# A change to a kernel

A Trainium2 kernel in Tile. Each change is traced through the code before it is run; then its result is given, and at the end why.

## The inputs

From the reference program:

~~~python
D_MODEL = 1024
BATCH = 1
SEQ = 512
DEPTH = 4
N_MIXERS = 3
GRID_W = 64
EPS = 1e-6
CONV_WIDTH = 31
NAT_HEADS = 16
NAT_HEAD_DIM = D_MODEL // NAT_HEADS
NAT_MAX_KH = 8
NAT_KW = 16
RET_HEADS = 4
RET_KEY_DIM = D_MODEL // RET_HEADS
RET_VAL_DIM = 2 * RET_KEY_DIM
RET_CHUNK = 128
RET_ROPE_BASE = 10000.0
FFN_DIM = ((8 * D_MODEL // 3 + 127) // 128) * 128
FFN_CONV_WIDTH = 3
N_CONV_LAYERS = (DEPTH + 2) // 3
N_NAT_LAYERS = (DEPTH + 1) // 3
N_RET_LAYERS = DEPTH // 3
kernel_name = 'hybrid_conv_nat_retention_encoder'
_drawn_inputs = setup_inputs
def setup_inputs(seed: int = 0) -> dict:
    key = jax.random.key(seed)
    ks = iter(jax.random.split(key, 32))
    f32 = jnp.float32
    D = D_MODEL
    def nrm(shape, scale):
        return jax.random.normal(next(ks), shape, f32) * scale
    def gain(shape):
        return 1.0 + nrm(shape, 0.02)
    ret_in = 2 * RET_HEADS * RET_KEY_DIM + 2 * RET_HEADS * RET_VAL_DIM
    hv = RET_HEADS * RET_VAL_DIM
    decay_base = 5.0 + jnp.arange(RET_HEADS, dtype=f32)
    return {
        'x': nrm((BATCH, SEQ, D), 1.0),
        'norm1_g': gain((DEPTH, D)),
        'norm2_g': gain((DEPTH, D)),
        'conv_w_in': nrm((N_CONV_LAYERS, D, 2 * D), D ** -0.5),
        'conv_b_in': nrm((N_CONV_LAYERS, 2 * D), 0.02),
        'conv_dw_w': nrm((N_CONV_LAYERS, CONV_WIDTH, D), CONV_WIDTH ** -0.5),
        'conv_dw_b': nrm((N_CONV_LAYERS, D), 0.02),
        'conv_ln_g': gain((N_CONV_LAYERS, D)),
        'conv_ln_b': nrm((N_CONV_LAYERS, D), 0.02),
        'conv_w_out': nrm((N_CONV_LAYERS, D, D), D ** -0.5),
        'nat_w_qkv': nrm((N_NAT_LAYERS, D, 3 * D), D ** -0.5),
        'nat_q_norm_g': gain((N_NAT_LAYERS, NAT_HEAD_DIM)),
        'nat_k_norm_g': gain((N_NAT_LAYERS, NAT_HEAD_DIM)),
        'nat_rpb': nrm((N_NAT_LAYERS, NAT_HEADS, 2 * NAT_MAX_KH - 1, 2 * NAT_KW - 1), 0.02),
        'nat_w_out': nrm((N_NAT_LAYERS, D, D), D ** -0.5),
        'ret_w_in': nrm((N_RET_LAYERS, D, ret_in), D ** -0.5),
        'ret_log2_inv_decay': decay_base[None, None, :] + nrm((N_RET_LAYERS, 2, RET_HEADS), 0.1),
        'ret_gn_g': gain((N_RET_LAYERS, hv)),
        'ret_w_out': nrm((N_RET_LAYERS, hv, D), hv ** -0.5),
        'ffn_w_up': nrm((DEPTH, D, 2 * FFN_DIM), D ** -0.5),
        'ffn_dw_w': nrm((DEPTH, FFN_CONV_WIDTH, 2 * FFN_DIM), FFN_CONV_WIDTH ** -0.5),
        'ffn_dw_b': nrm((DEPTH, 2 * FFN_DIM), 0.02),
        'ffn_w_down': nrm((DEPTH, FFN_DIM, D), FFN_DIM ** -0.5),
    }
def setup_inputs(seed=0):
    import zlib
    import numpy as np
    out = dict(_drawn_inputs(seed))
    spreads = {}
    factors = {'nat_q_norm_g': 8.0, 'nat_k_norm_g': 8.0, 'nat_rpb': 8.0, 'ret_gn_g': 6.624}
    for name, (base, spread) in spreads.items():
        noise = np.random.default_rng([zlib.crc32(name.encode()), seed]).standard_normal(out[name].shape)
        drawn = base * np.exp(spread * noise) if base else spread * noise
        out[name] = __import__('jax').numpy.asarray(drawn.astype(out[name].dtype))
    for name, factor in factors.items():
        out[name] = (out[name] * factor).astype(out[name].dtype)
    return out
~~~

## The kernel

This version passes the check below. Parts that the changes do not touch are left out, as marked.

~~~python
from contextlib import ExitStack, contextmanager
import concourse.bass as bass
import concourse.tile as tile
from concourse import mybir
from concourse.masks import make_identity
from concourse._compat import with_exitstack
F32 = mybir.dt.float32
F32R = mybir.dt.float32r
I32 = mybir.dt.int32
AF = mybir.ActivationFunctionType
ALU = mybir.AluOpType
AX = mybir.AxisListType
MUL, ADD, SUB = ALU.mult, ALU.add, ALU.subtract
PSUM = bass.MemoryType.PSUM
P = 128
T = 512
D = 1024
KD = D // P
DEPTH = 4
EPS = 1e-6
CW = 31
FT = 22
FC = 3
NH = 16
HD = 64
RH = 4
DTAB = 896
COLS = {}
_n = 0
for _name, _w in (
    ("n1g", 32), ("n2g", 32), ("cbin", 32), ("clg", 16), ("clb", 16), ("qg", 1), ("kg", 1), ("gng", 16), ("logd", 8),
    ("fdw", 4 * 44 * FC), ("fdb", 4 * 44), ("cwd", 2 * CW), ("cbd", 2),
):
    COLS[_name] = _n
    _n += _w
NPAR = _n
STAGES = None
PRE = True
HV = {0: (0, 256), 2: (256, 512), 4: (512, 1024)}
PF = (0,)
S2 = (2, 4, 2, 2)
GS = 2
NQK = 1
RW = "tile"
SH = 4
PH = 8
NQ = T // PH
QL = NQ + 4
SLOTS = ((1, 0, 0, 8), (0, 128, 0, 7), (4, 240, 1, 7), (2, 352, 0, 8), (3, 480, 0, 8))
GW = 608
NPS = (3, 5)
NTMP = 3
NE = 3
NO = 6
NBM = 2
NORM = "D"
NORDER = "p0 a0 p1 a1 p2 w0 a2 p3 a3 w12 w3".split()
NRAW = 2
HPO = 100000
NQZ = 2
BNG = ((0, 16, 16), (16, 28, 24), (28, 30, 30), (30, 31, 31), (31, 32, 32))
NWARM = 13
CD = 6
CORDER = (CD, 0, 1, 2, 3, 4, 5, 7)
CTAPS = (0, 3, 5, 5, 5, 5, 5, 3, 0, 0)
PARTS = ((0, 4), (4, 8))
PART_COL = (0, 2048)
REST = 16
SLOT_H = 4
NT_FFN = 7
NWS = 3
SCALED = (5, 7, 5, 5)
UPS = ((10, 12, 18, 19), (11, 13, 18, 19), (10, 12, 18, 19), (10, 12, 18, 19))
COMBO = (4, 5, 6, 7)
ACC = tuple(n for n in range(3, 2 * FT, 2) if n // 2 not in (8, 9, 16, 17))
@with_exitstack
def tile_trunk(
    ctx: ExitStack,
    tc: tile.TileContext,
    xT, par, cos, sin, nmask, rel,
    cw_in, cdw, cdb, cw_out, nat_qkv, rpb, nat_out,
    ret_qk, ret_v, ret_g, ret_out, f_up, f_us, f_down, f_rest,
    out,
):
    nc = tc.nc
    const = ctx.enter_context(tc.tile_pool(name="const", bufs=1))
    wraw = ctx.enter_context(tc.tile_pool(name="wraw", bufs=NRAW))
    whi = ctx.enter_context(tc.tile_pool(name="whi", bufs=3))
    wlo = ctx.enter_context(tc.tile_pool(name="wlo", bufs=3))
    small = ctx.enter_context(tc.tile_pool(name="small", bufs=6))
    uid = [0]
    def nm(s):
        uid[0] += 1
        return f"{s}{uid[0]}"
    cur = {}
    def stage_pools(st, tmps, na, nb):
        cur["t"] = st.enter_context(tc.tile_pool(name=nm("tmp"), bufs=tmps, reuse_waits=RW))
        cur["a"] = st.enter_context(tc.tile_pool(name=nm("psa"), bufs=na, space=PSUM, reuse_waits=RW))
        cur["b"] = cur["a"] if nb == 0 else st.enter_context(
            tc.tile_pool(name=nm("psb"), bufs=nb, space=PSUM, reuse_waits=RW))
    psa, psb = "a", "b"
    def bank(which):
        return cur[which].tile([P, T], F32, tag="ps", name=nm("ps"))
    def t512(dt=F32):
        return cur["t"].tile([P, T], dt, tag="t", name=nm("t"))
    def sm(w, dt=F32):
        if w <= 4:
            return small.tile([P, 4], dt, tag="s4", name=nm("sm"), bufs=24)[:, :w]
        if w <= 8:
            return small.tile([P, 8], dt, tag="s8", name=nm("sm"), bufs=8)[:, :w]
        return small.tile([P, 16], dt, tag="s16", name=nm("sm"), bufs=16)[:, :w]
    ident = const.tile([P, P], F32, tag="ident", name="ident")
    make_identity(nc, ident)
    zero = const.tile([P, 1], F32, tag="zero", name="zero")
    nc.vector.memset(zero, 0.0)
    epst = const.tile([P, 1], F32, tag="eps", name="epst")
    nc.vector.memset(epst, EPS)
    x = [const.tile([P, T], F32, tag=f"x{k}", name=f"x{k}") for k in range(KD)]
    xhi = [const.tile([P, T], F32R, tag=f"xh{k}", name=f"xh{k}") for k in range(KD)]
    xlo = [const.tile([P, T], F32R, tag=f"xl{k}", name=f"xl{k}") for k in range(KD)]
    pt = const.tile([P, NPAR], F32, tag="par", name="par")
    png = const.tile([P, 64], F32, tag="png", name="png")
    nc.scalar.dma_start(png, par[:, :64])
    def pc(name, i=0, w=1):
        c = COLS[name] + i
        if c < 64:
            return png[:, c:c + w]
        return pt[:, c:c + w]
    rstd_bc = const.tile([P, T], F32, tag="rbc", name="rstd_bc")
    sqacc = const.tile([P, T], F32, tag="sqacc", name="sqacc")
    rstd_col = const.tile([P, 4], F32, tag="rcol", name="rstd_col")
    def hp():
        return tc.high_priority(None if HPO < 0 else HPO) if HPO else ExitStack()
    def load_raw(src, n):
        raw = wraw.tile([P, D], F32, tag="wr", name=nm("wr"))
        state["load"] = nc.sync.dma_start(raw[:, :n], src)
        return raw
    def load_w(src, n, eng=nc.vector):
        return split_w(load_raw(src, n), n, eng)
    def split_w(raw, n, eng):
        hi = whi.tile([P, D], F32R, tag="wh", name=nm("wh"))
        lo = wlo.tile([P, D], F32R, tag="wl", name=nm("wl"))
        nc.scalar.copy(hi[:, :n], raw[:, :n])
        eng.tensor_tensor(lo[:, :n], raw[:, :n], hi[:, :n].bitcast(F32), SUB)
        return hi, lo
    def load_w_acc(src, n):
        raw = load_raw(src, n)
        hi = whi.tile([P, D], F32R, tag="wh", name=nm("wh"))
        lo = wlo.tile([P, D], F32R, tag="wl", name=nm("wl"))
        nc.scalar.copy(hi[:, :n], raw[:, :n])
        nc.scalar.activation(lo[:, :n], raw[:, :n], AF.Copy, scale=-1.0)
        nc.gpsimd.dma_start(lo[:, :n], src.bitcast(F32R), accum_op=ADD)
        return hi, lo
    def mm3(o, wh, wl, ah, al, first, last, free=False):
        nc.tensor.matmul(o, wh, ah, start=first, stop=False, skip_group_check=free)
        nc.tensor.matmul(o, wh, al, start=False, stop=False, skip_group_check=free)
        nc.tensor.matmul(o, wl, ah, start=False, stop=last, skip_group_check=free)
    def mm3s(o, wh, wl, ah, al, first, last):
        nc.tensor.matmul(o, ah, wh, start=first, stop=False)
        nc.tensor.matmul(o, ah, wl, start=False, stop=False)
        nc.tensor.matmul(o, al, wh, start=False, stop=last)
    def split(src, hi, lo, n=None):
        state["cast"] = nc.scalar.copy(hi, src)
        return nc.vector.tensor_tensor(lo, src, hi.bitcast(F32), SUB)
# ... lines 165 to 177 left out
    def rsqrt_act(var, w):
        v, q, y, a, r = sm(w), sm(w), sm(w), sm(w), sm(w)
        nc.vector.tensor_scalar(v, var, EPS, None, ADD)
        nc.scalar.activation(q, var, AF.Sqrt, bias=epst)
        state["sqrt"] = nc.scalar.activation(sm(1), q[:, :1], AF.Silu)
        nc.vector.reciprocal(y, q)
        nc.vector.scalar_tensor_tensor(a, y, -0.5, y, MUL, MUL)
        nc.vector.tensor_tensor(a, a, v, MUL)
        nc.vector.scalar_tensor_tensor(r, a, 1.5, y, ADD, MUL)
        return r
    def colsum(acc, ps):
        for b in range(4):
            nc.tensor.transpose(ps[:, b * P:(b + 1) * P], acc[:, b * P:(b + 1) * P], ident)
        c = sm(4)
        nc.vector.tensor_reduce(c, ps.rearrange("p (b f) -> p b f", b=4), AX.X, ADD)
        return c
    def bcast(col, ps):
        for b in range(4):
            nc.tensor.transpose(
                ps[:, b * P:(b + 1) * P], col[:, b:b + 1].broadcast_to([P, P]), ident)
    state = {"late": [], "squares": []}
    dram = ctx.enter_context(tc.tile_pool(name="dram", bufs=1, space=bass.MemoryType.DRAM))
    xd = [dram.tile([P, T], F32, tag=f"xd{k}", name=f"xd{k}") for k in range(KD)]
    @contextmanager
    def behind(*names):
        with ExitStack() as st:
            for n in names:
                st.enter_context(tc.issue_after(state[n].ins))
            yield
    def prep(k, gname, gi, perm=False, square=True, late=0):
        g = pc(gname, gi + k)
        src = x[k]
# ... lines 210 to 215 left out
        def low():
            nc.vector.scalar_tensor_tensor(ol, src, g, oh.bitcast(F32), MUL, SUB)
# ... lines 218 to 221 left out
        if late == 2:
            state["squares"].append(lambda: squares(k, src, perm, wait=True))
        elif square:
            squares(k, src, perm)
    def squares(k, src, perm=False, eng=None, wait=False):
        eng = eng or state.get("sq", nc.gpsimd)
        sq = t512() if k else sqacc
        nc.scalar.activation(sq.rearrange("p (c r) -> p r c", r=8) if perm else sq, src, AF.Square)
        if k == 0 and wait:
            state["wait"] = nc.gpsimd.tensor_copy(sm(1), xlo[KD - 1][:, :1].bitcast(F32))
        if k:
            with tc.issue_after(state["wait"].ins) if wait else ExitStack():
                eng.tensor_tensor(sqacc, sq, sqacc, ADD)
    def stats1(ps=None):
        ps = bank(psb) if ps is None else ps
        c = colsum(sqacc, ps)
        v = sm(4)
        nc.vector.tensor_scalar(v, c, 1.0 / D, EPS, MUL, ADD)
        r = rsqrt(v, 4)
        nc.vector.tensor_copy(rstd_col, r)
    def stats2(phased=None):
        ps = bank(psb)
        bcast(rstd_col, ps)
        nc.scalar.copy(rstd_bc, ps)
        if phased is not None:
            nc.scalar.copy(phased, ps.rearrange("p (q s) -> p s q", s=PH))
    def residual(k, ps, perm=False):
        if perm:
            state["res"] = nc.vector.tensor_tensor(
                x[k].rearrange("p (r c) -> p r c", r=8),
                ps.rearrange("p (c r) -> p r c", r=8),
                x[k].rearrange("p (r c) -> p r c", r=8), ADD)
        else:
            nc.vector.tensor_tensor(x[k], ps, x[k], ADD)
    def ffn(l, after):
        with ExitStack() as st:
            stage_pools(st, NT_FFN, 8, 0)
            hp = st.enter_context(tc.tile_pool(name=nm("ffn"), bufs=1, reuse_waits=RW))
            def up(n):
                c = n // 2 + FT * (n % 2)
                ps = bank(psa)
                acc = n in ACC
                wh, wl = load_w_acc(f_up[l, c], D) if acc else load_w(f_up[l, c], D)
                for k in range(KD):
                    s = slice(k * P, (k + 1) * P)
                    if acc:
                        nc.tensor.matmul(ps, wh[:, s], xhi[k], start=k == 0, stop=False)
                        nc.tensor.matmul(ps, wh[:, s], xlo[k], start=False, stop=False)
                    else:
                        mm3(ps, wh[:, s], wl[:, s], xhi[k], xlo[k], k == 0, k == KD - 1)
                for k in range(KD if acc else 0):
                    nc.tensor.matmul(ps, wl[:, k * P:(k + 1) * P], xhi[k], start=False, stop=k == KD - 1)
                if n == 3 and l == 1:
                    stats1(state["spare"])
                if n == S2[l]:
                    stats2()
                    scale_first()
                if n == SCALED[l] - 1:
                    scale_rest()
                return ps
            def scale_first():
                for k in range(KD):
                    nc.vector.scalar_tensor_tensor(
                        x[k], x[k], pc("n2g", l * 8 + k), rstd_bc, MUL, MUL)
            def scale_rest():
                for k in range(KD):
                    split(x[k], xhi[k], xlo[k])
            ch, cl = {}, {}
            def combos(p):
                e, o = x[2 * p], x[2 * p + 1]
                c = hp.tile([P, D], F32, tag="ws", name=nm("cx"), bufs=NWS)
                q = [c[:, i * 256:(i + 1) * 256] for i in range(4)]
                nc.vector.tensor_tensor(q[0], e[:, 256:], e[:, :256], SUB)
                nc.vector.tensor_tensor(q[1], o[:, :256], e[:, :256], SUB)
                nc.vector.scalar_tensor_tensor(q[2], o[:, :256], -1.0, q[0], MUL, SUB)
                nc.vector.scalar_tensor_tensor(q[3], q[2], -1.0, o[:, 256:], MUL, SUB)
                cl[p] = hp.tile([P, D], F32R, tag=f"cl{p}", name=nm("cl"))
                for k, h in ((2 * p, slice(0, T)), (2 * p + 1, slice(T, D))):
                    ch[k] = const.tile([P, T], F32R, tag=f"x{k}", name=nm("ch"))
                    split(c[:, h], ch[k], cl[p][:, h])
            def xblock(p, b):
                if b in (1, 2, 3):
                    k, c = 2 * p + (b > 1), slice(256 * (b % 2), 256 * (b % 2) + 256)
                    return xhi[k][:, c], xlo[k][:, c]
                i = {4: 0, 5: 1, 0: 2, 6: 3}[b]
                return (ch[2 * p + i // 2][:, i % 2 * 256:i % 2 * 256 + 256],
                        cl[p][:, i * 256:(i + 1) * 256])
            open_macro, ahead = [], {}
            def uprod(o, w, b, start, stop=True):
                for p in range(4):
                    s = slice(p * P, (p + 1) * P)
                    mm3(o, w[0][:, s], w[1][:, s], *xblock(p, b),
                        start and p == 0, stop and p == 3, True)
            def finish_up():
                if open_macro:
                    w, v, s12 = open_macro.pop()
                    uprod(v[:, :256], w["sg"], 2, False)
                    uprod(v[:, 256:], w["a12"], 3, True)
                    nc.vector.tensor_tensor(s12, v, s12, ADD)
            def up_macro(j):
                w = weights(*ahead.pop(j))
                xb, v = bank(psa), bank(psa)
                xc = xb[:, :256]
                s12, u2 = t512(), t512()
                uprod(xc, w["a11"], 1, True)
                nc.scalar.copy(s12[:, 256:], xc)
                uprod(v[:, 256:], w["a22"], 6, True)
                uprod(xc, w["s2"], 0, False)
                nc.scalar.copy(s12[:, :256], xc)
                uprod(v[:, :256], w["s1"], 4, True)
                uprod(xc, w["s3"], 5, False)
                finish_up()
# ... lines 334 to 339 left out
            def mid(j, pv, pg):
# ... lines 341 to 357 left out
                if j >= REST:
                    nc.vector.tensor_tensor(acc[0], acc[0], acc[1], MUL)
                    r = j - REST
                    if r % 3 == 0:
                        for h in "hl":
                            t = hp.tile([P, 7, 256], F32R, tag=f"H{h}{r // 3}", name=nm("H" + h))
# ... lines 364 to 368 left out
                if j % 2 == 0:
                    cur_f["F"] = hp.tile([P, 7, 256], F32, tag="F", name=nm("F"))
                F, b = cur_f["F"], 2 * (j % 2)
                nc.vector.tensor_tensor(F[:, b:b + 2, :].rearrange("p a b -> p (a b)"), acc[0], acc[1], MUL)
                if j % 2 == 0:
                    return
                nc.vector.tensor_tensor(
                    F[:, 4:6, :], F[:, 1:3, :], F[:, :1, :].broadcast_to([P, 2, 256]), SUB)
                nc.vector.scalar_tensor_tensor(F[:, 0, :], F[:, 2, :], -1.0, F[:, 4, :], MUL, SUB)
                nc.vector.scalar_tensor_tensor(F[:, 6, :], F[:, 0, :], -1.0, F[:, 3, :], MUL, SUB)
                hi = hp.tile([P, 7, 256], F32R, tag=f"Hh{p % SLOT_H}", name=nm("Hh"))
                lo = hp.tile([P, 7, 256], F32R, tag=f"Hl{p % SLOT_H}", name=nm("Hl"))
                split(F, hi, lo)
                H[p] = (hi, lo)
            def up_first():
                spare = bank(psa)
                pss, ws = [], []
                for n in range(2):
                    pss.append(bank(psa))
                    raw = load_raw(f_up[l, n * FT], D)
                    with behind("att") if l == 1 else ExitStack():
                        ws.append(split_w(raw, D, nc.gpsimd if n in PF and l != 1 else nc.vector))
                with tc.issue_after(state["res"].ins) if l == 1 else ExitStack():
                    while state["late"]:
                        state["late"].pop(0)()
                    while state["squares"]:
                        state["squares"].pop(0)()
                for k in range(KD):
                    s = slice(k * P, (k + 1) * P)
                    for ps, (wh, wl) in zip(pss, ws):
                        nc.tensor.matmul(ps, wh[:, s], xhi[k], start=k == 0, stop=False)
                        nc.tensor.matmul(ps, wl[:, s], xhi[k], start=False, stop=False)
                for k in range(KD):
                    s = slice(k * P, (k + 1) * P)
                    for ps, (wh, wl) in zip(pss, ws):
                        nc.tensor.matmul(ps, wh[:, s], xlo[k], start=False, stop=k == KD - 1)
                if l != 1:
                    stats1(spare)
                else:
                    state["spare"] = spare
                return pss
            def sums(src, gate=None):
                n = src.shape[-1] // 4
                r13 = hp.tile([P, D], F32, tag="ws", name=nm("ws"), bufs=NWS)
                sg = hp.tile([P, D], F32, tag="wq", name=nm("wq"))
                with tc.issue_after(gate.ins) if gate else ExitStack():
                    nc.sync.dma_start(
                        r13[:, :2 * n].rearrange("p (b n) -> p b n", b=2),
                        src[:, 2 * n:3 * n].unsqueeze(1).broadcast_to([P, 2, n]))
                    nc.gpsimd.dma_start(r13[:, :2 * n], src[:, :2 * n], accum_op=ADD)
                    nc.sync.dma_start(sg[:, n:2 * n], src[:, 3 * n:])
                return src, r13, sg
            def weights(src, r13, sg):
                n = src.shape[-1] // 4
                r1 = load_raw(src[:, :2 * n], 2 * n)
                w1 = split_w(r1, 2 * n, nc.vector)
                w13 = split_w(r13, 2 * n, nc.vector)
                r2 = r13[:, n:2 * n]
                nc.vector.tensor_tensor(r2, r2, r1[:, :n], ADD)
                h2 = hp.tile([P, T], F32R, tag="h2", name=nm("h2"))
                l2 = hp.tile([P, T], F32R, tag="l2", name=nm("l2"))
                split(r2, h2[:, :n], l2[:, :n])
                nc.vector.tensor_tensor(sg[:, :n], r2, sg[:, n:2 * n], ADD)
                h4 = hp.tile([P, D], F32R, tag="h4", name=nm("h4"))
                l4 = hp.tile([P, D], F32R, tag="l4", name=nm("l4"))
                split(sg[:, :2 * n], h4[:, :2 * n], l4[:, :2 * n])
                u = lambda w, b: (w[0][:, b * n:(b + 1) * n], w[1][:, b * n:(b + 1) * n])
                return {"a11": u(w1, 0), "a22": u(w1, 1), "s3": u(w13, 0), "s1": u(w13, 1),
                        "s2": u((h2, l2), 0), "sg": u((h4, l4), 0), "a12": u((h4, l4), 1)}
            def down_w(i, q, gate=None):
                p0, p1 = PARTS[q]
                c = PART_COL[q]
                return weights(*sums(f_down[l, i][:, c:c + 4 * (p1 - p0) * P], gate))
            def prod(o, w, q, b, start, stop=True, part=None):
                p0, p1 = PARTS[q]
                for p in part or range(p0, p1):
                    s = slice((p - p0) * P, (p - p0 + 1) * P)
                    hi, lo = H[p]
                    mm3(o, w[0][:, s], w[1][:, s], hi[:, b, :], lo[:, b, :],
                        start and p == p0, stop and p == p1 - 1, True)
            def down(q, first, late, filler):
                p0, p1 = PARTS[q]
                def finish(i, w, v, s12):
                    prod(v[:, :256], w["sg"], q, 2, False)
                    prod(v[:, 256:], w["a12"], q, 3, True)
                    nc.vector.tensor_tensor(s12, v, s12, ADD)
                    nc.gpsimd.dma_start(xd[2 * i + 1], s12, accum_op=ADD)
                prev = None
                for i in range(4):
                    w = down_w(i, q) if i else first
                    xb, v = bank(psa), bank(psa)
                    xc = xb[:, :256]
                    s12 = t512()
                    if i == 0:
                        prod(xc, w["a11"], q, 1, True, part=range(p0, p1 - 1))
                        prod(v[:, 256:], w["a22"], q, 6, True, part=range(p0, p1 - 1))
                    now = range(p1 - 1, p1) if i == 0 else None
                    prod(xc, w["a11"], q, 1, True, part=now)
                    nc.scalar.copy(s12[:, 256:], xc)
                    prod(v[:, 256:], w["a22"], q, 6, True, part=now)
                    prod(xc, w["s2"], q, 0, False)
                    nc.scalar.copy(s12[:, :256], xc)
                    prod(v[:, :256], w["s1"], q, 4, True)
                    prod(xc, w["s3"], q, 5, False)
                    u2 = t512()
                    nc.scalar.activation(u2.rearrange("p (h t) -> p h t", h=2),
                                         xc.unsqueeze(1).broadcast_to([P, 2, 256]), AF.Copy, scale=-1.0)
                    nc.vector.tensor_tensor(u2, u2, v, SUB)
                    nc.gpsimd.dma_start(xd[2 * i], u2, accum_op=ADD)
                    if prev:
                        finish(*prev)
                    prev = (i, w, v, s12)
                late()
                filler()
                finish(*prev)
            def down_rest():
                kn = FT - REST
                def term(ps, w, k, c=slice(0, T)):
                    s = slice(k * P, (k + 1) * P)
                    h, m = rest[REST + k]
                    mm3(ps[:, c], w[0][:, s], w[1][:, s], h[:, c], m[:, c], k == 0, k == kn - 1)
                load = lambda o: load_w(f_rest[l, o], kn * P)
                first = [(bank(psa), load(o)) for o in range(3)]
                for ps, w in first:
                    for k in range(kn - 1):
                        term(ps, w, k)
                for o in range(KD):
                    if o >= KD - 1 - (l == 1):
                        w = load(o)
                        for c in (slice(0, 256), slice(256, 512)):
                            ps = bank(psa)
                            for k in range(kn):
                                term(ps, w, k, c)
                            nc.vector.tensor_tensor(x[o][:, c], ps[:, c], x[o][:, c], ADD)
                            if l == DEPTH - 1:
                                store(o, c)
                        if l < DEPTH - 1:
                            after(o)
                        continue
                    if o < len(first):
                        ps, w = first[o]
                        term(ps, w, kn - 1)
                    else:
                        ps, w = bank(psa), load(o)
                        for k in range(kn):
                            term(ps, w, k)
                    residual(o, ps)
                    after(o)
            ups = up_first()
            for k in range(KD):
                nc.sync.dma_start(xd[k], x[k])
            done, n = 0, 2
            def mids(upto):
                nonlocal done
                while done < upto:
                    for _ in mid(done, ups[2 * done], ups[2 * done + 1]):
                        pass
                    done += 1
            def fetch_sums(j):
                if j in UPS[l] and j not in ahead:
                    ahead[j] = sums(f_us[l, UPS[l].index(j)], state["load"])
            def ups_of(j):
                nonlocal n
                fetch_sums(j + 1)
                if j in UPS[l] and n < 2 * j + 2:
                    ups.extend(up_macro(j))
                    n += 2
                while n < 2 * j + 2:
                    ups.append(up(n))
                    finish_up()
                    n += 1
                if j in COMBO:
                    combos(COMBO.index(j))
            starts = {2 * p1 + (l == 1 and q == 0): q for q, (_, p1) in enumerate(PARTS)}
            for j in range(1, FT):
                ups_of(j)
                w0 = down_w(0, starts[j], state["load"]) if j in starts else None
                if n > S2[l]:
                    mids(j)
                if w0:
                    down(starts[j], w0, lambda: mids(j + 1), lambda: ups_of(j + 1))
            mids(FT)
            for k in range(KD):
                x[k] = const.tile([P, T], F32, tag=f"x{k}", name=nm("x"))
                nc.gpsimd.dma_start(x[k], xd[k])
            state["sq"] = nc.vector
            down_rest()
            del state["sq"]
    def conv(j, after):
        with ExitStack() as st:
            stage_pools(st, 8, 4, 4)
            cp = st.enter_context(tc.tile_pool(name=nm("cv"), bufs=1, reuse_waits=RW))
            y = cp.tile([P, SH, D], F32, tag="y", name=nm("y"))
            bias = cp.tile([P, D], F32, tag="bias", name=nm("bias"))
            early = kind == "conv" and j == 0 and bool(first)
            if not early:
                nc.scalar.dma_start(bias, cdb[j])
            bst = cp.tile([P, SH, len(BNG), 6], F32, tag="bst", name=nm("bst"))
            rph = cp.tile([P, PH, NQ], F32, tag="rph", name=nm("rph"))
            with ExitStack() as s2:
                up = s2.enter_context(tc.tile_pool(name=nm("cvu"), bufs=1, reuse_waits=RW))
                dp = s2.enter_context(tc.tile_pool(name=nm("cvd"), bufs=2, reuse_waits=RW))
                us = [up.tile([P, PH, QL], F32, tag=f"u{i}", name=nm("u")) for i in range(2)]
                ud = up.tile([P, T + CW - 1], F32, tag="ud", name=nm("ud"))
                yd = up.tile([P, T], F32, tag="yd", name=nm("yd"))
                nc.vector.memset(ud[:, :CW // 2], 0.0)
                nc.vector.memset(ud[:, T + CW // 2:], 0.0)
                for u in us:
                    nc.vector.memset(u[:, :, :2], 0.0)
                    nc.vector.memset(u[:, :, QL - 2:], 0.0)
                def after_squares(ap):
                    nc.vector.tensor_copy(ap, sqacc[:, :1])
                def front(m):
                    where = psb if early and m == CD else psa
                    pa, pg = bank(where), bank(where)
                    ws = state.pop("first", None) if m == CD else None
                    if ws:
                        for k in range(KD):
                            s = slice(k * P, (k + 1) * P)
                            for ps, (wh, wl) in zip((pa, pg), ws):
                                mm3(ps, wh[:, s], wl[:, s], xhi[k], xlo[k], k == 0, k == KD - 1)
                        after_squares(bias[:, :1])
                        nc.scalar.dma_start(bias, cdb[j])
                        stats1()
                        stats2(rph)
                    else:
                        for (ps, c) in ((pg, m + 8), (pa, m)):
                            wh, wl = load_w(cw_in[j, c], D)
                            for k in range(KD):
                                s = slice(k * P, (k + 1) * P)
                                mm3(ps, wh[:, s], wl[:, s], xhi[k], xlo[k], k == 0, k == KD - 1)
                            if m == CD:
                                stats2(rph) if c == m else stats1()
                    ta, tg = t512(), t512()
                    rb = rstd_bc
                    if m != CD:
                        ta, tg = (t.rearrange("p (s q) -> p s q", s=PH) for t in (ta, tg))
                        pa, pg = (t.rearrange("p (q s) -> p s q", s=PH) for t in (pa, pg))
                        rb = rph
                    nc.vector.tensor_tensor(tg, pg, rb, MUL)
                    nc.scalar.activation(tg, tg, AF.Sigmoid, bias=pc("cbin", j * 16 + 8 + m))
                    nc.vector.tensor_tensor(ta, pa, rb, MUL)
                    if m == CD:
                        nc.vector.scalar_tensor_tensor(
                            ud[:, CW // 2:CW // 2 + T], ta, pc("cbin", j * 16 + m), tg, ADD, MUL)
# ... lines 614 to 617 left out
                    xf = dp.tile([P, PH, QL], F32, tag="xf", name=nm("xf"))
                    for b in range(PH):
                        nc.gpsimd.dma_start(xf[:, b, :], u[16 * b:16 * b + 16])
                    X = dp.tile([P, PH, 2, QL], F32R, tag="X", name=nm("X"), bufs=3)
# ... lines 622 to 632 left out
                            def half(ap, h, order):
                                return ap.rearrange(order + " -> p h q r", h=2, r=SH)[:, h]
# ... lines 635 to 644 left out
                def taps(m, X, half):
                    last = m == 7 and half == 1
                    pss = [bank(psb) for _ in range(2 if last else 1)]
                    for i in range(2):
                        ps = pss[-1] if i else pss[0]
                        b = half * 2 + i
                        raw = dp.tile([P, 2 * GW], F32, tag="wraw", name=nm("wraw"), bufs=5)
                        if early and m * 4 + b < 5:
                            after_squares(raw[:, :1])
                        nc.sync.dma_start(raw, cdw[j, m * 4 + b])
                        W = dp.tile([P, 2, 2 * GW], F32R, tag="W", name=nm("W"), bufs=3)
                        with tc.issue_after(state["u"].ins) if early and m * 4 + b < 5 else ExitStack():
                            split(raw, W[:, 0], W[:, 1])
                        for g in range(2):
                            xg = X[:, b * 2 + g]
                            for a, w0, r0, nr in SLOTS:
                                o = ps[:NQ, (i * 2 + g) * P + r0 * 16:(i * 2 + g) * P + (r0 + nr) * 16]
                                w = slice(g * GW + w0, g * GW + w0 + nr * 16)
                                q = slice(a, a + NQ)
                                nc.tensor.matmul(o, xg[:, 0, q], W[:, 0, w], start=a == 1, stop=False)
# ... lines 665 to 683 left out
                    if last:
                        wp = bank(psa)
                        with tc.issue_after(mm.ins):
                            for _ in range(NWARM):
                                nc.tensor.matmul(wp, xhi[0][:, :P], xhi[0], start=True, stop=True)
                        with tc.issue_after(state["cast"].ins):
                            nc.scalar.activation(sm(1), zero, AF.Sqrt)
# ... lines 691 to 704 left out
            sp = st.enter_context(tc.tile_pool(name=nm("cvs"), bufs=1, reuse_waits=RW))
            sh = [sp.tile([P, T], F32R, tag=f"sh{k}", name=nm("sh")) for k in range(8)]
            sl = [sp.tile([P, T], F32R, tag=f"sl{k}", name=nm("sl")) for k in range(8)]
            def norm(k):
# ... lines 709 to 711 left out
                t = sp.tile([P, T], F32, tag="yn", name=nm("yn"), bufs=4)
# ... lines 713 to 724 left out
            def out_mm(ps, w, k, c=slice(0, T)):
                s = slice(k * P, (k + 1) * P)
                mm3(ps[:, c], w[0][:, s], w[1][:, s], sh[k][:, c], sl[k][:, c],
                    k == 0 and c.start == 0, k == 7)
            def finish(o, ps):
                xv = x[o].rearrange("p (q h r) -> p q h r", h=2, r=SH)
                nc.vector.tensor_tensor(xv, ps.rearrange("p (r h q) -> p q h r", r=SH, h=2), xv, ADD)
                after(o)
            w0, w1 = load_w(cw_out[j, 0], D), load_w(cw_out[j, 1], D)
            p0, p1 = bank(psa), bank(psa)
            norm(0)
            for k in range(8):
                if k < 7:
                    norm(k + 1)
                for c in (slice(0, 256), slice(256, 512)) if k == 0 else (slice(0, T),):
                    out_mm(p0, w0, k, c)
                    out_mm(p1, w1, k, c)
            finish(0, p0)
            finish(1, p1)
            for o in range(2, 8):
                ps = bank(psa)
                if o in (3, 4):
                    w = tuple(sp.tile([P, D], F32R, tag=f"w{o}{i}", name=nm("wx")) for i in range(2))
# ... lines 748 to 754 left out
    def nat(after):
        PER = 4
        with ExitStack() as st:
            stage_pools(st, NTMP, *NPS)
            np1 = st.enter_context(tc.tile_pool(name=nm("nat"), bufs=1, reuse_waits=RW))
            np2 = st.enter_context(tc.tile_pool(name=nm("nat2"), bufs=2, reuse_waits=RW))
            mask = np1.tile([P, 3, 256], F32, tag="mask", name=nm("mask"))
            nc.scalar.dma_start(mask, nmask.rearrange("p (v k) -> p v k", v=3))
            kstart = (0, 64, 192, 256)
            qzs = [[np1.tile([P, 2, T], F32R, tag=f"qz{n}{i}", name=nm("qz")) for i in range(2)]
                   for n in range(NQZ)]
            zz = np1.tile([P, 1], F32, tag="zz", name=nm("zz"))
# ... lines 767 to 771 left out
            def part_proj(g, part):
                pss = [bank(psa), bank(psa)]
                ws = [load_w(nat_qkv[part, g, kc], D) for kc in range(2)]
                for tb in range(4):
                    for k in range(KD):
# ... lines 777 to 779 left out
                        mm3s(pss[tb // 2][:, (tb % 2) * 256:(tb % 2) * 256 + 256],
                             wh[:, s], wl[:, s], xhi[k][:, q], xlo[k][:, q],
                             k == 0, k == KD - 1)
                    if g == 0 and part == 0 and tb == 1:
                        stats1()
                return [pss[tb // 2][:, (tb % 2) * 256:(tb % 2) * 256 + 256] for tb in range(4)]
            def proj(g):
                qk = np2.tile([P, 2, 4, 256], F32, tag="qk", name=nm("qk"), bufs=NQK)
                for part in range(2):
                    pss = part_proj(g, part)
                    with hp():
                        ss = np2.tile([P, 16], F32, tag="ss", name=nm("ss"))
# ... lines 792 to 814 left out
                va = np2.tile([P, 4, 2, 256], F32R, tag="va", name=nm("va"))
                vs = np2.tile([P, 3, 2, 256], F32R, tag="vs", name=nm("vs"))
# ... lines 817 to 827 left out
            def att_prep(g, pi, qk):
                qz = qzs[(2 * g + pi) % NQZ]
                kh = np2.tile([P, T], F32R, tag="kh", name=nm("kh"))
                kl = np2.tile([P, T], F32R, tag="kl", name=nm("kl"))
# ... lines 832 to 847 left out
            def att_pair(g, pi, qz, kh, kl, va, vs):
                hi = np1.tile([P, T], F32R, tag="oh", name=nm("oh"), bufs=NO)
                lo = np1.tile([P, T], F32R, tag="ol", name=nm("ol"), bufs=NO)
                bms = []
                for i2 in range(2):
                    W = np2.tile([P, 384], F32, tag="W", name=nm("W"))
                    nc.sync.dma_start(W, wd[g * PER + pi * 2 + i2])
                    bm = np1.tile([P, 3, 256], F32, tag="bm", name=nm("bm"), bufs=NBM)
# ... lines 856 to 866 left out
            def att_step(g, pi, i2, pr, qz, kh, kl, bm, va, vs):
                hh = pi * 2 + i2
                S = bank(psb)
                for i in range(2):
# ... lines 871 to 873 left out
                    mm3(S[:, i * 256:(i + 1) * 256], qz[i2][:, 0, qs], qz[i2][:, 1, qs],
                        kh[:, ks], kl[:, ks], True, True)
                e = np1.tile([P, T], F32, tag="e", name=nm("e"), bufs=NE)
                mn, sx, rx = sm(2), sm(2), sm(2)
# ... lines 878 to 886 left out
                for i in range(2):
                    ei = e[:, i * 256:(i + 1) * 256]
                    if g == 3 and i == 1:
                        nc.scalar.activation(ei, ei, AF.Copy, scale=rx[:, i:i + 1])
                    else:
# ... lines 892 to 894 left out
                ph = np2.tile([P, T], F32R, tag="ph", name=nm("ph"))
                pl = np2.tile([P, T], F32R, tag="pl", name=nm("pl"))
# ... lines 897 to 907 left out
            def att(g, qk, va, vs):
                if PRE:
                    pre = [att_prep(g, pi, qk) for pi in range(2)]
                    return [att_pair(g, pi, *pre[pi], va, vs) for pi in range(2)]
                return [att_pair(g, pi, *att_prep(g, pi, qk), va, vs) for pi in range(2)]
            def wout(gs, ohl):
                n = 2 * len(gs)
                for o4 in range(2):
                    ws = [load_w(nat_out[g, o4], D) for g in gs]
                    for oi in range(4):
                        o = o4 * 4 + oi
                        ps = bank(psa)
                        for k in range(n):
                            wh, wl = ws[k // 2]
                            s = slice((oi * 2 + k % 2) * P, (oi * 2 + k % 2 + 1) * P)
                            mm3(ps, wh[:, s], wl[:, s], ohl[k][0], ohl[k][1], k == 0, k == n - 1)
                        residual(o, ps, perm=True)
                        if gs[-1] == 3:
                            after(o)
# ... lines 927 to 936 left out
    def log_gamma(rp):
        def sm(w, dt=F32):
            return rp.tile([P, 8], dt, tag="lgt", name=nm("lgt"), bufs=8)
# ... lines 940 to 983 left out
    def ret(after):
        with ExitStack() as st:
            stage_pools(st, 9, 4, 4)
            rp = st.enter_context(tc.tile_pool(name=nm("ret"), bufs=1, reuse_waits=RW))
            for n in ("z", "s", "s2", "ser", "w", "m", "ln"):
                lg[n] = rp.tile([P, 8], F32, tag="lg" + n, name=nm("lg"))
            lgam = log_gamma(rp)
            cs = rp.tile([P, T], F32, tag="cs", name=nm("cs"))
            sn = rp.tile([P, T], F32, tag="sn", name=nm("sn"))
            nc.scalar.dma_start(cs, cos)
            nc.scalar.dma_start(sn, sin)
            rl = rp.tile([P, DTAB], F32, tag="rel", name=nm("rel"))
            nc.scalar.dma_start(rl, rel)
            def table(h):
                tb = rp.tile([P, DTAB], F32, tag="dt", name=nm("dt"))
                t2 = rp.tile([P, DTAB], F32, tag="dt2", name=nm("dt2"))
                nc.vector.tensor_scalar(tb, rl, 0.0, lgam[:, h:h + 1], ALU.max, MUL)
                nc.vector.tensor_scalar(t2, rl, 0.0, lgam[:, 4 + h:5 + h], ALU.min, MUL)
                nc.vector.tensor_tensor(tb, tb, t2, SUB)
                nc.scalar.activation(tb, tb, AF.Exp)
                return tb
            def qkproj(h):
                res = []
                for part in range(2):
                    pp = []
                    for i in range(2):
# ... lines 1010 to 1014 left out
                        pp.append(ps)
                        if h == 0 and part == 0:
                            stats1() if i == 0 else stats2()
                    if h == 0 and part == 0:
                        nc.vector.tensor_tensor(cs, cs, rstd_bc, MUL)
                        nc.vector.tensor_tensor(sn, sn, rstd_bc, MUL)
# ... lines 1021 to 1027 left out
                    for i in range(2):
                        hi = rp.tile([P, T], F32R, tag=f"qk{part}{i}h", name=nm("qkh"))
                        lo = rp.tile([P, T], F32R, tag=f"qk{part}{i}l", name=nm("qkl"))
# ... lines 1031 to 1033 left out
            def vproj(h):
# ... lines 1035 to 1045 left out
                for tb in range(4):
                    hi = rp.tile([P, T], F32R, tag=f"v{tb}h", name=nm("vh"))
                    lo = rp.tile([P, T], F32R, tag=f"v{tb}l", name=nm("vl"))
# ... lines 1049 to 1053 left out
            def scores(h, qk, tb):
                aa = []
                for a in range(4):
# ... lines 1057 to 1065 left out
                    hi = rp.tile([P, T], F32R, tag=f"a{a}h", name=nm("ah"))
                    lo = rp.tile([P, T], F32R, tag=f"a{a}l", name=nm("al"))
# ... lines 1068 to 1070 left out
            def gproj(h, i0, i1):
                gs = []
                for i in range(i0, i1):
# ... lines 1074 to 1080 left out
                    gt = rp.tile([P, T], F32, tag=f"g{i}", name=nm("g"))
# ... lines 1082 to 1084 left out
            def av(h, aa, vv):
                oo = []
                for ib in range(4):
# ... lines 1088 to 1092 left out
                    bs = small.tile([P, 6], F32, tag="bs", name=nm("bs"))
                    nc.vector.bn_stats(bs, ps)
                    mv = small.tile([P, 2], F32, tag="mv", name=nm("mv"))
# ... lines 1096 to 1099 left out
                    o = rp.tile([P, T], F32, tag=f"o{ib}", name=nm("o"))
# ... lines 1101 to 1103 left out
            def gate(h, oo, gs, e0, e1):
                yy = []
                for e in range(e0, e1):
# ... lines 1107 to 1113 left out
                    hi = rp.tile([P, T], F32R, tag=tag + "h", name=nm("yh"))
                    lo = rp.tile([P, T], F32R, tag=tag + "l", name=nm("yl"))
# ... lines 1116 to 1118 left out
            def wout(h, yy):
                for o2 in range(4):
                    wh, wl = load_w(ret_out[h, o2], D)
                    for oi in range(2):
                        ps = bank(psa)
                        for e in range(4):
                            s = slice((oi * 4 + e) * P, (oi * 4 + e + 1) * P)
                            mm3(ps, wh[:, s], wl[:, s], yy[e][0], yy[e][1], e == 0, e == 3)
                        residual(o2 * 2 + oi, ps)
            def part(ps, w, yy, oi, first, last):
                for e in range(4):
                    s = slice((oi * 4 + e) * P, (oi * 4 + e + 1) * P)
                    mm3(ps, w[0][:, s], w[1][:, s], yy[e][0], yy[e][1],
                        first and e == 0, last and e == 3)
            def pair_wout(pss, h, o2, yy):
                w = load_w(ret_out[h, o2], D)
                for oi in range(2):
                    part(pss[oi], w, yy, oi, h == 2, h == 3)
                    if h == 3:
                        residual(o2 * 2 + oi, pss[oi])
                        after(o2 * 2 + oi)
            qk, vv = qkproj(0), vproj(0)
            for h in range(RH):
# ... lines 1142 to 1145 left out
                if h < 3:
                    qk = qkproj(h + 1)
                    yy = gate(h, oo, gs, 0, 4)
                    vv = vproj(h + 1)
                    if h < 2:
# ... lines 1151 to 1153 left out
                else:
                    gs += gproj(h, 3, 4)
                    y3 = gate(h, oo, gs, 0, 4)
                    early = []
                    for o2 in range(2):
# ... lines 1159 to 1166 left out
    def nat_bias():
        gp = dram.tile([NH, 8, 504], F32, tag="gp", name="gp")
        wd = dram.tile([NH, P, 384], F32, tag="wd", name="wd")
        with tc.tile_pool(name="zp", bufs=1) as zp:
            z = zp.tile([P, 504], F32, tag="z", name="z")
# ... lines 1172 to 1185 left out
    def prep_for(i):
        kind, l = seq[i]
        return lambda k: prep(k, "n2g" if kind == "ffn" else "n1g", l * 8, kind == "nat", late=(1 + (l == 1)) * (kind == "ffn"))
    def store(k, c=slice(0, T)):
        nc.sync.dma_start(out[k * P:(k + 1) * P, c], x[k][:, c])
    def load_x(k):
        nc.sync.dma_start(x[k], xT[k * P:(k + 1) * P, :])
    kind, l = seq[0]
    first = []
    if kind == "conv":
        for c in (CD, CD + 8):
            first.append((wraw.tile([P, D], F32, tag="wr", name=nm("wr")),
                          whi.tile([P, D], F32R, tag="wh", name=nm("wh")),
                          wlo.tile([P, D], F32R, tag="wl", name=nm("wl")),
                          cw_in[l // 3, c]))
    halves = HV
    for k in range(KD):
        if k in halves:
            a, b = halves[k]
            load_x(k)
            for i, (raw, hi, lo, src) in enumerate(first):
                (nc.scalar if i and k < 4 else nc.sync).dma_start(raw[:, a:b], src[:, a:b])
        else:
            load_x(k)
    nc.sync.dma_start(pt[:, 64:], par[:, 64:])
    with ExitStack() as st:
# ... lines 1212 to 1214 left out
        for _ in range(10):
            nc.tensor.matmul(wp, wz[:, :P], wz, start=True, stop=True)
        for k in range(KD):
            for i in range(2):
                if k in halves and first:
                    a, b = halves[k]
                    raw, hi, lo, src = first[i]
                    split(raw[:, a:b], hi[:, a:b], lo[:, a:b])
                if i == 0:
                    prep(k, "n2g" if kind == "ffn" else "n1g", l * 8, kind == "nat", square=False)
        with tc.issue_after(state["hi"].ins):
            for k in range(KD):
                squares(k, x[k], kind == "nat", nc.vector)
    if first:
        state["first"] = [f[1:3] for f in first]
    wd = None
    for i, (kind, l) in enumerate(seq):
        if wd is None and (i > 0 or kind == "nat"):
            wd = nat_bias()
        after = prep_for(i + 1) if i + 1 < len(seq) else store
# ... lines 1235 to 1242 left out
def _layout(inp):
    import numpy as np
    f = {k: np.asarray(v) for k, v in inp.items()}
    def tiles(w):
        *lead, a, b = w.shape
        w = w.reshape(*lead, a // P, P, b // P, P)
        n = len(lead)
        w = w.transpose(*range(n), n + 2, n + 1, n, n + 3)
        return w.reshape(*lead, b // P, P, a)
    def cols(v):
        *lead, a = v.shape
        return np.moveaxis(v.reshape(-1, P), 1, 0)
    par = np.zeros((P, NPAR), np.float32)
    def put(name, v):
        par[:, COLS[name]:COLS[name] + v.shape[1]] = v
# ... lines 1258 to 1304 left out
    fus = np.stack([np.stack([np.concatenate(
        [fu[l, :, par, :, j + c].transpose(1, 0, 2).reshape(P, T)
         for c, par in ((0, 0), (FT, 1), (FT, 0), (0, 1))], -1) for j in UPS[l]]) for l in range(DEPTH)])
    fd = f["ffn_w_down"].reshape(4, FT, P, 8, P)
    macros = []
    for i in range(4):
        units = [fd[:, 2 * p0 + par:2 * p1:2, :, o] for p0, p1 in PARTS
                 for o, par in ((2 * i + 1, 0), (2 * i, 1), (2 * i, 0), (2 * i + 1, 1))]
        macros.append(np.concatenate(
# ... lines 1314 to 1316 left out
    arrays = {
# ... lines 1318 to 1335 left out
        "f_us": fus,
        "f_down": fdown,
        "f_rest": frest,
    }
    return {k: np.ascontiguousarray(v) for k, v in arrays.items()}
def kernel(**inputs):
# ... lines 1342 to 1346 left out
    args = [
        nc.dram_tensor(f"in_{n}", a.shape, mybir.dt.from_np(a.dtype), kind="ExternalInput").ap()
        for n, a in arrays.items()
    ]
    args.append(nc.dram_tensor("out_0", (D, T), F32, kind="ExternalOutput").ap())
    with tile.TileContext(nc, schedule_with_timeline_sim=True) as tc:
        tile_trunk(tc, *args)
    r = run_bass_kernel_spmd(nc, [{f"in_{n}": a for n, a in arrays.items()}], core_ids=[0])
    return np.ascontiguousarray(r.results[0]["out_0"].T)[None]
~~~

## The check

Each version is built for the chip and then run in the instruction-level simulator with its race detector on. The run must end, and the outputs must be finite and agree with the reference within bounds. A version can fail by a data race, a semaphore race, a deadlock, NaN or inf, wrong values, a read of memory that it has not written, or a refusal by the build. The simulator fills memory that was never written with NaN and refuses most reads of bytes that still belong to an earlier tile. Tile gives a tile its slot at its first write; tiles of one tag take their slots in the order in which the code first writes them, while other ready work may be reordered; a deadlock over slots is found when the kernel is built. The race detector takes semaphore waits and drains, with what follows from them, as order. Queue order serves between TensorE's matmuls and transposes, except in the row-tile case below; on another engine it does not order a compute instruction's write after an earlier compute instruction's read, whatever the distance. It also counts as data races, when nothing orders them, two engines on one PSUM bank and 32-partition quadrant, reads included; two matmuls from different row tiles of one tiling mode into one bank and quadrant; and two Pool instructions in which different Q7 cores both read or both write the same 16 partitions, the cores being counted from each operand's start partition. A wait on an engine's compute instruction covers its earlier compute instructions. Most reads of SBUF or PSUM bytes last written under another tensor's name are refused, padding included.

## Change 1, to the kernel above

~~~diff
--- before.py
+++ after.py
@@ -70,8 +70,9 @@
 NT_FFN = 7
 NWS = 3
 SCALED = (5, 7, 5, 5)
-UPS = ((10, 12, 18, 19), (11, 13, 18, 19), (10, 12, 18, 19), (10, 12, 18, 19))
-COMBO = (4, 5, 6, 7)
+UPS = ((10, 11, 18, 19), (11, 12, 18, 19), (10, 11, 18, 19), (10, 11, 18, 19))
+COMBO = (4,5,6,7)
+LATEW = True
 ACC = tuple(n for n in range(3, 2 * FT, 2) if n // 2 not in (8, 9, 16, 17))
 @with_exitstack
 def tile_trunk(
@@ -435,10 +436,10 @@
                 u = lambda w, b: (w[0][:, b * n:(b + 1) * n], w[1][:, b * n:(b + 1) * n])
                 return {"a11": u(w1, 0), "a22": u(w1, 1), "s3": u(w13, 0), "s1": u(w13, 1),
                         "s2": u((h2, l2), 0), "sg": u((h4, l4), 0), "a12": u((h4, l4), 1)}
-            def down_w(i, q, gate=None):
+            def down_sums(i, q, gate=None):
                 p0, p1 = PARTS[q]
                 c = PART_COL[q]
-                return weights(*sums(f_down[l, i][:, c:c + 4 * (p1 - p0) * P], gate))
+                return sums(f_down[l, i][:, c:c + 4 * (p1 - p0) * P], gate)
             def prod(o, w, q, b, start, stop=True, part=None):
                 p0, p1 = PARTS[q]
                 for p in part or range(p0, p1):
@@ -455,7 +456,7 @@
                     nc.gpsimd.dma_start(xd[2 * i + 1], s12, accum_op=ADD)
                 prev = None
                 for i in range(4):
-                    w = down_w(i, q) if i else first
+                    w = weights(*down_sums(i, q)) if i else first
                     xb, v = bank(psa), bank(psa)
                     xc = xb[:, :256]
                     s12 = t512()
@@ -537,14 +538,19 @@
                     ups.append(up(n))
                     finish_up()
                     n += 1
-                if j in COMBO:
-                    combos(COMBO.index(j))
+                for p in range(4):
+                    if COMBO[p] == j:
+                        combos(p)
             starts = {2 * p1 + (l == 1 and q == 0): q for q, (_, p1) in enumerate(PARTS)}
             for j in range(1, FT):
                 ups_of(j)
-                w0 = down_w(0, starts[j], state["load"]) if j in starts else None
+                w0 = down_sums(0, starts[j], state["load"]) if j in starts else None
+                if w0 and not LATEW:
+                    w0 = weights(*w0)
                 if n > S2[l]:
                     mids(j)
+                if w0 and LATEW:
+                    w0 = weights(*w0)
                 if w0:
                     down(starts[j], w0, lambda: mids(j + 1), lambda: ups_of(j + 1))
             mids(FT)
~~~

### Trace

1. The diff, hunk by hunk.
   - Constants: the second macro of `UPS` moves from 12 to 11 in layers 0, 2 and 3, and from 13 to 12 in layer 1. `COMBO` keeps its values. `LATEW = True` is new.
   - `down_w` becomes `down_sums`, which returns only the result of `sums`. It touches tags "ws" and "wq".
   - In `down`, trips i=1..3 call `weights(*down_sums(i, q))`, on tags wr, wh, wl, h2, l2, h4, l4.
   - The combos lookup becomes a loop over p in 0..3.
   - In the main loop, `down_sums` stays before `mids(j)`. The call to `weights` now follows `mids(j)`.

2. Are types and values right in the main loop? `w0` is first the tuple `(src, r13, sg)`, which is truthy. With `LATEW` true, the first test leaves it alone and `weights(*w0)` makes the dict that `down` reads as `first`. When j is not in `starts`, `w0` is None and all tests skip. This closes on those lines.

3. Is combos called the same number of times? j=4,5,6,7 give p=0,1,2,3 once each in the main loop. The filler calls `ups_of(j + 1)` with j+1 equal to 9 (10 in layer 1) or 17, none of them in `COMBO`, so no combination is built twice. Every `ch` and `cl` exists before the first macro at 10 or 11.

4. Does moving `weights` behind `mids(j)` change any dependence? `starts` is {8:0, 16:1}, with 9 in place of 8 for layer 1. At j=8, `sums` writes r13 and sg by DMA. The `accum_op=ADD` DMA touches the same r13 bytes as the first DMA, and Tile orders that pair. Then `mids(8)` runs mid(7), and only then does `weights` read r13 and sg. Tile derives the waits from the accesses, so the longer distance removes no wait.

5. Can mid(7) need something that the later `weights` frees? The printed lines of `mid` write tags F, Hh, Hl (and H.. from REST on) and read `ups` entries. None is a weight tag. The r13 slot (ws) and the sg slot (wq, one buffer) are held across mid, and nothing printed in `mid` requests ws or wq. Lines 341 to 357 are left out. The PSUM banks of `ups[14]` and `ups[15]` are released by mid itself. No slot cycle follows from the printed lines.

6. Does `down` find its H tiles? For q=0 it needs H[0..3], so mids 0 to 7. At j=8 `mids(8)` has traced them. In layer 1 at j=9, `mids(9)` has traced one more. For q=1 at j=16, `mids(16)` covers H[4..7]. The order relative to `down` is unchanged.

7. In layer 1, `late` runs mid(9) and writes H[4] under tag Hh0 before the last `finish` reads H[0]. The write must wait for H[0]'s release. Does that finish need anything after H[4]? `finish` needs `w`, `v` and `s12` of i=3, all traced earlier, and the filler `up(20)` and `up(21)` do not read H. The hunk changes none of these, so the wait can be met.

8. The adjacent macros, layer 0. The filler at j=8 calls `ups_of(9)`: `fetch_sums(10)` fills `ahead[10]`, and up(18) and up(19) bring n to 20. At j=9 the fetch is skipped because 10 is in `ahead`. At j=10, `fetch_sums(11)` is traced before `up_macro(10)`. Is the single "wq" slot a deadlock? sg(11) waits for sg(10), whose readers are in weights(10), traced later. Those readers need r1(10), loaded on the sync queue after sg(11) in code. The r1 tag is wr, not wq, and it carries no `issue_after` edge on sg(11), so the scheduler may issue it while sg(11) waits for a slot. The tags ws (three slots) hold r13(10) and r13(11) together.

9. Does the pair 18, 19 use the same form? `ups_of(18)` likewise calls `fetch_sums(19)` before `up_macro(18)`. There too the filler at 16 ran `ups_of(17)`. The steps from the `down` start to the macros are +2, +3 in both cases. In layer 1 the start at 9 gives 11 and 12, again +2, +3.

10. h4 and l4 have one slot each. Macro 10's units sg and a12 are read only in `finish_up`, which `up_macro(11)` calls after its own weights and five products. h4(11) must wait for that finish. Do the five products need h4(11)? They read a11, a22, s2, s1 and s3, from w1, w13 and h2/l2. h2(10) was read by `w["s2"]` inside `up_macro(10)`, before the finish. So PE reaches finish of 10 without h4(11), then h4(11) is granted. No cycle.

11. wh and wl have three slots. w1 and w13 of macro 10 are freed by its own products, before `finish_up`. w1 and w13 of macro 11 take two slots. No demand exceeds three.

12. When are s12 and v of macro 10 complete? Previously `up(22)` was followed by `finish_up()`. Now `finish_up` sits inside `up_macro(11)`, and mid(10) is traced by `mids(11)` after it. Macro 11 is finished by `finish_up()` after `up(24)`, before mid(11) in `mids(12)`. `open_macro` holds at most one entry at the pop, provided left-out lines 334 to 339 append after it. In layer 1 the indices shift by one.

13. Temporaries: s12 and u2 of both macros hold 4 of the 7 "t" slots before mid(10). The `down` tiles are finished by then, since `finish(*prev)` ends `down` before j=10. mid's own tiles are partly left out. The pair 18, 19 raises the same demand; here the printed difference is that mid writes F and H instead of the REST tiles, all in tags other than "t". H[5] takes Hh1, whose old reader H[1] ended with part 0. F's one slot passes from pair to pair after `split`.

14. PSUM: macro 10 and 11 need xb and v each, 4 banks, plus the two of up(18) and up(19) awaiting mid(9), which makes 6 of 8. xb(10) is freed once u2 is formed. The two halves of v share one bank and use `skip_group_check`. Their first writer is a22 with start True, then s1 with start True into the other half. Does the second `start` destroy the first half's partial? The Trainium skill's page on PSUM says `first_mm` clears bits over the whole bank and quadrant, not data. The a22 group is complete before s1 starts, and later `a12` goes to [256:] with start True and `sg` to [:256] with start False; those flags are in unchanged code.
   - That last point needs the order: `sg` runs first and accumulates on the s1 bits, then `a12` starts afresh and overwrites a22's half. u2 has to read v before that. The u2 lines are left out in `up_macro`, but in `down` u2 reads v before finish, so the design is consistent.
   - With adjacent macros the finish comes later, never earlier.

15. Weight data: `fus` iterates `UPS[l]`, still four entries per layer, and the kernel indexes by `UPS[l].index(j)`. Column j+c stays in range. Layer 0's j=12 now loads `f_up[l, 12]` and `f_up[l, 34]`; j=13 in layer 1 loads 13 and 35. n=25 and n=27 are in `ACC`, handled by `load_w_acc`. The filling of `f_up` is left out, but direct indexing by c implies a full rectangular array.

16. Weighing: dtypes and tile sizes stay. The riskiest access is sg(11) written while sg(10) is still needed. It closes on slot order, on r1 lying in another tag, and on the later `sg` being requested in the same form at 18, 19. The remaining risk is a slot cycle through mid's unseen lines. The forecast is that the version passes.

Verdict before the run: it passes the check (chance of passing: 87 in 100).

### Result

The version passed the check. It also gave the right result on a Trainium2 chip.

## Why change 1 passed

A near version deadlocked:

~~~text
DeadlockException: Deadlock detected!
Tile wq588_4491 (needed by I-4494, InstDMACopy from kernel.py::419) is waiting for a slot of tag 'wq' of pool 'ffn289' (bufs=1); all of that tag's slots are held by wq578_4424.
Tile ws621_4721 (needed by I-4723, InstDMACopy from kernel.py::415) is waiting for a slot of tag 'ws' of pool 'ffn289' (bufs=3); all of that tag's slots are held by ws577_4423, ws587_4490, ws606_4601.
Tile wr657_4980 (needed by I-4981, InstDMACopy from kernel.py::136) is waiting for a slot of tag 'wr' of pool 'wraw' (bufs=2); all of that tag's slots are held by wr623_4726, wr638_4846.
[cut]
~~~

From that version to this one:

~~~diff
--- before.py
+++ after.py
@@ -71,6 +71,7 @@
 NWS = 3
 SCALED = (5, 7, 5, 5)
-UPS = ((10, 11, 17, 18, 19), (11, 12, 17, 18, 19), (10, 11, 17, 18, 19), (10, 11, 17, 18, 19))
-COMBO = (4, 5, 6, 7)
+UPS = ((10, 11, 18, 19), (11, 12, 18, 19), (10, 11, 18, 19), (10, 11, 18, 19))
+COMBO = (4,5,6,7)
+LATEW = True
 ACC = tuple(n for n in range(3, 2 * FT, 2) if n // 2 not in (8, 9, 16, 17))
 @with_exitstack
@@ -436,8 +437,8 @@
                 return {"a11": u(w1, 0), "a22": u(w1, 1), "s3": u(w13, 0), "s1": u(w13, 1),
                         "s2": u((h2, l2), 0), "sg": u((h4, l4), 0), "a12": u((h4, l4), 1)}
-            def down_w(i, q, gate=None):
+            def down_sums(i, q, gate=None):
                 p0, p1 = PARTS[q]
                 c = PART_COL[q]
-                return weights(*sums(f_down[l, i][:, c:c + 4 * (p1 - p0) * P], gate))
+                return sums(f_down[l, i][:, c:c + 4 * (p1 - p0) * P], gate)
             def prod(o, w, q, b, start, stop=True, part=None):
                 p0, p1 = PARTS[q]
@@ -456,5 +457,5 @@
                 prev = None
                 for i in range(4):
-                    w = down_w(i, q) if i else first
+                    w = weights(*down_sums(i, q)) if i else first
                     xb, v = bank(psa), bank(psa)
                     xc = xb[:, :256]
@@ -538,12 +539,17 @@
                     finish_up()
                     n += 1
-                if j in COMBO:
-                    combos(COMBO.index(j))
+                for p in range(4):
+                    if COMBO[p] == j:
+                        combos(p)
             starts = {2 * p1 + (l == 1 and q == 0): q for q, (_, p1) in enumerate(PARTS)}
             for j in range(1, FT):
                 ups_of(j)
-                w0 = down_w(0, starts[j], state["load"]) if j in starts else None
+                w0 = down_sums(0, starts[j], state["load"]) if j in starts else None
+                if w0 and not LATEW:
+                    w0 = weights(*w0)
                 if n > S2[l]:
                     mids(j)
+                if w0 and LATEW:
+                    w0 = weights(*w0)
                 if w0:
                     down(starts[j], w0, lambda: mids(j + 1), lambda: ups_of(j + 1))
~~~

The easy place to break is the single "wq" slot around `down`, since `fetch_sums(j + 1)` runs at the top of `ups_of(j)`.

The near version had 17 in `UPS`. At j=16, `ups_of(16)` fetched macro 17's sums (ws577, wq578). Up(32) and up(33) take eight names (579 to 586), so ws587 and wq588 are `down`'s first sums. The message shows wq588 waiting on wq578. Only `weights` of macro 17 can release it, and that is traced in the filler, after all four trips. By the name count wr657 is likely its raw load. It waits for wr623 and wr638, the loads of trips 2 and 3. Trip 2's ws621 waits on ws577, ws587 and ws606, so the circle closes.

Here `UPS` holds 10, 11, 18, 19 (11, 12 in layer 1), while the starts are 8 (9) and 16. No entry equals a start plus one, so `if j in UPS[l] and j not in ahead` leaves wq free when `down` begins. Macro 18's sums come in the filler, after `down`'s. The rule, from the code and message: a one-slot tile must not be fetched before other tiles of its tag and read after them where its readers need slots that those tiles' own users hold. Here sg(11) is still fetched before sg(10) is read, but nothing that sg(10)'s readers need waits for sg(11). Late `weights` alone, with 17 kept, would leave this order (not run).

The trace in hindsight. Steps 8 and 9 decided it. Step 8 followed the single "wq" slot between adjacent macros; step 9 counted both pairs at +2 and +3 from the `down` start. Neither said that +1 is the fatal distance, because `fetch_sums(j + 1)` would then precede `down`'s own sums. Step 16 named only `sg(11)` against `sg(10)` as the riskiest access. Steps 5, 12, 13, 14 and 15 rested partly on left-out lines of `mid`, `up_macro` and `_layout`. The pass settles the doubts about slots, banks and the filling of `f_up`.

To carry over. When the list of prefetched macros changes, check for each one-slot tag that no prefetch is first written before a block that both takes and reads tiles of the same tag, and read only after that block.
